# A change to a kernel

A Trainium2 kernel in raw Bass. Each change is traced through the code before it is run; then its result is given, and at the end why.

## The inputs

From the reference program:

~~~python
D_MODEL = 1024
BATCH = 1
SEQ = 256
DEPTH = 2
MIX_WIDTH = D_MODEL
POOL_WIDTH = MIX_WIDTH // 2
POOL_WINDOWS = (2, 4, 8, 16)
POOL_GROUPS = len(POOL_WINDOWS)
POOL_GC = POOL_WIDTH // POOL_GROUPS
N_HEADS = 4
QK_NOPE = 128
QK_ROPE = 64
V_HEAD = 128
QK_HEAD = QK_NOPE + QK_ROPE
MLA_WIDTH = N_HEADS * V_HEAD
Q_LORA = 384
KV_LORA = 256
ROPE_THETA = 10000.0
SOFTMAX_SCALE = 1.0 / math.sqrt(QK_HEAD)
Q_BLOCK = 128
IN_COLS = POOL_WIDTH + Q_LORA + KV_LORA + QK_ROPE
D_FF = 2816
N_SUBLAYERS = 3
EPS = 1e-6
DEPTH_2 = 1
D_MIX = D_MODEL
D_SSM = D_MIX // 2
D_ATTN = D_MIX - D_SSM
SSM_GROUP = 16
N_SSM_GROUPS = D_SSM // SSM_GROUP
SSM_STATE = 64
DT_MIN = 1e-3
DT_MAX = 1e-1
HEAD_DIM = 64
N_HEADS_2 = D_ATTN // HEAD_DIM
MOBA_BLOCK = 256
MOBA_TOPK = 3
Q_CHUNK = 16
D_FF_2 = -(-8 * D_MODEL // (3 * 256)) * 256
RMS_EPS = 1e-6
_first_inputs = second_inputs
_narrow_inputs = second_inputs
_drawn_inputs = setup_inputs
def setup_inputs(seed=0):
    out = dict(first_inputs(seed))
    for name, value in second_inputs(seed + 1).items():
        if name != "x":
            out[name + "_2"] = value
    return out
def setup_inputs(seed=0):
    import zlib
    import numpy as np
    out = dict(_drawn_inputs(seed))
    spreads = {}
    factors = {'q_a_norm': 3.371, 'ssm_a_re_2': 2.887}
    for name, (base, spread) in spreads.items():
        noise = np.random.default_rng([zlib.crc32(name.encode()), seed]).standard_normal(out[name].shape)
        drawn = base * np.exp(spread * noise) if base else spread * noise
        out[name] = __import__('jax').numpy.asarray(drawn.astype(out[name].dtype))
    for name, factor in factors.items():
        out[name] = (out[name] * factor).astype(out[name].dtype)
    return out
~~~

## The kernel

This version passes the check below. Parts that the changes do not touch are left out, as marked.

~~~python
import math
from contextlib import ExitStack
import numpy as np
import concourse.bass as bass
from concourse import mybir
F32 = mybir.dt.float32
F32R = mybir.dt.float32r
I32 = mybir.dt.int32
ALU = mybir.AluOpType
ACT = mybir.ActivationFunctionType
AX = mybir.AxisListType
P = 128
D = 1024
S = 256
TT = S // P
KC = D // P
FF = 2816
FB = FF // P
DEPTH = 2
# ... lines 20 to 23 left out
QCH, KVCH = 3, 2
# ... lines 25 to 40 left out
C_FREQ, C_SIGN, C_ARE, C_AIM, C_DT, C_ID = 0, 1, 2, 18, 34, 50
C_FOLD = C_ID + P
C_RATIO = C_FOLD + P
C_MASK = C_RATIO + 4 * PADT
C_BRE = C_MASK + 384
# ... lines 46 to 57 stand in the diff
        if n == parts - 1:
            out.append(float(np.float32(rest)))
        else:
            scale = 2.0 ** (bits - 1 - math.floor(math.log2(rest)))
            out.append(math.floor(rest * scale) / scale)
        rest -= out[-1]
    return out
class Steps:
    def __init__(self, engine, sem):
        self.engine, self.sem, self.n = engine, sem, 0
    def did(self, instruction):
        instruction.then_inc(self.sem, 1)
        self.n += 1
    def settle(self):
        self.engine.wait_ge(self.sem, self.n)
    def then(self, instruction):
        self.did(instruction)
        self.settle()
def program(nc, x_in, positions, consts, cols, rows, ada, ffn_gu, ffn_dn, mix_w, mix2_w, out):
    ctx = ExitStack()
    with ctx:
        def sem(name):
            return ctx.enter_context(nc.semaphore(name))
        def bank(name):
            return ctx.enter_context(nc.psum_tensor(name, [P, 512], F32))
# ... lines 83 to 88 left out
        hT = sb(ctx, "hT", [P, KC, S])
# ... lines 90 to 98 left out
        gate_b = sb(ctx, "gate_b", [P, D])
        cst = sb(ctx, "cst", [P, C_N])
        lc = sb(ctx, "lc", [P, L_N])
# ... lines 102 to 105 left out
        mod_raw = sb(ctx, "mod_raw", [P, 3 * DEPTH, 3 * KC])
        mods = sb(ctx, "mods", [P, 16])
        gg = sb(ctx, "gg", [P, KC])
        gs = sb(ctx, "gs", [P, KC])
# ... lines 110 to 113 left out
        mag = sb(ctx, "mag", [P, ST])
        cos1 = sb(ctx, "cos1", [P, ST])
        sin1 = sb(ctx, "sin1", [P, ST])
        cre = sb(ctx, "cre", [P, ST])
        cim = sb(ctx, "cim", [P, ST])
# ... lines 119 to 124 stand in the diff
        area = ExitStack()
        stage = sb(area, "stage", [P, STAGES, D])
        area.close()
        ecos = sb(ctx, "ecos", [P, ST, S])
        esin = sb(ctx, "esin", [P, ST, S])
        bbd = sb(ctx, "bbd", [P, 2, UT, 4, 2, 16])
        area = ExitStack()
        c_row = sb(area, "c_row", [P, D])
        area.close()
        row_b = sb(ctx, "row_b", [P, D])
# ... lines 135 to 141 left out
        pro = sb(work, "pro", [P, STAGES, D])
# ... lines 143 to 206 left out
        sig = hT[:, 0:UT, :]
        rmax2 = sb(work, "rmax2", [P, HEADS2, 2])
        negm2 = sb(work, "negm2", [P, HEADS2, 2])
        psum2, prec2 = (sp[:, r, :].rearrange("p (t h) -> p t h", t=2) for r in (5, 6))
        work.close()
        pos_i = hT[:, 3, :].bitcast(I32)
        gu_bank = [bank("gu_bank0"), bank("gu_bank1")]
        yb = [bank(f"y_bank{n}") for n in range(4)]
        tb = [bank("t_bank0"), bank("t_bank1")]
        zb = [*gu_bank, *tb]
        x_loaded, cst_loaded, masks_loaded, pos_loaded, lc_loaded, c_loaded = (
# ... lines 218 to 224 stand in the diff
        wg_loaded, rows_loaded, stored = sem("wg_loaded"), [sem("row_loaded0"), sem("row_loaded1")], sem("stored")
        dve_step, act_step, pool_step = sem("dve_step"), sem("act_step"), sem("pool_step")
        ones_set, c_ready, bbd_done = sem("ones_set"), sem("c_ready"), sem("bbd_done")
        prep_act, prep_args, prep_dve = sem("prep_act"), sem("prep_args"), sem("prep_dve")
        mod_done, gg_done = sem("mod_done"), sem("gg_done")
        x_ready, sq_done, part_done, ss_ps, rms_ready, t_ready = sem("x_ready"), sem("sq_done"), sem("part_done"), sem("ss_ps"), sem("rms_ready"), sem("t_ready")
        fsq_done, fpart_done, fss_ps, fms_ready, frms_ready, xf_ready, xf_ps, x_tok_copied = (
            sem("fsq_done"), sem("fpart_done"), sem("fss_ps"), sem("fms_ready"), sem("frms_ready"), sem("xf_ready"), sem("xf_ps"), sem("x_tok_copied"))
        x_tok_ready, tok_rooted, xn_ready, tr_ready, hT_ready = sem("x_tok_ready"), sem("tok_rooted"), sem("xn_ready"), sem("tr_ready"), sem("hT_ready")
        hT_hi_done, hT_lo_done = sem("hT_hi_done"), sem("hT_lo_done")
        gu_hi_done, gu_lo_done, dn_hi_done, dn_lo_done = sem("gu_hi_done"), sem("gu_lo_done"), sem("dn_hi_done"), sem("dn_lo_done")
        gu1_hi_half = sem("gu1_hi_half")
        gu_ps, silu_done, prod_done, act_hi_done, act_done, dn_used, y_ps = (
            sem("gu_ps"), sem("silu_done"), sem("prod_done"), sem("act_hi_done"), sem("act_done"), sem("dn_used"), sem("y_ps"))
        tile_ps, tile_out, wout_done, mix_done = sem("tile_ps"), sem("tile_out"), sem("wout_done"), sem("mix_done")
        w_hi_done, w_lo_done = sem("w_hi_done"), sem("w_lo_done")
        sq_ready, lat_ss, lat_rooted, lat_done = sem("sq_ready"), sem("lat_ss"), sem("lat_rooted"), sem("lat_done")
        kr_turned, kr_ps, kr_ready, qr_ready, diff_ready = sem("kr_turned"), sem("kr_ps"), sem("kr_ready"), sem("qr_ready"), sem("diff_ready")
        sc_ps, sm_done, negm_ready, p_ready, pn_ready = sem("sc_ps"), sem("sm_done"), sem("negm_ready"), sem("p_ready"), sem("pn_ready")
        tables_done, bb_ps, bb_done, bu_ps, bu_used, scanned, turned, states_done, c_ps, skip_done, v_used = (
            sem("tables_done"), sem("bb_ps"), sem("bb_done"), sem("bu_ps"), sem("bu_used"), sem("scanned"), sem("turned"), sem("states_done"),
            sem("c_ps"), sem("skip_done"), sem("v_used"))
        gelu_done, glu_ps, sig_done, glu_done, sq2_done, ssm_ss, ssm_rooted, mix2_done = (
            sem("gelu_done"), sem("glu_ps"), sem("sig_done"), sem("glu_done"), sem("sq2_done"), sem("ssm_ss"), sem("ssm_rooted"), sem("mix2_done"))
        sc2_ps, sm2_done, negm2_done, p2_done, pt_ps, pt_out, o_ps, o_done, o_rooted, on_done, ot_ps, kz_zero = (
            sem("sc2_ps"), sem("sm2_done"), sem("negm2_done"), sem("p2_done"), sem("pt_ps"), sem("pt_out"), sem("o_ps"), sem("o_done"),
            sem("o_rooted"), sem("on_done"), sem("ot_ps"), sem("kz_zero"))
        post_sq, post_rooted = sem("post_sq"), sem("post_rooted")
        block = ctx.enter_context(nc.Block())
        def half(b):
            return slice(512 * b, 512 * (b + 1))
        def tok(t):
            return slice(P * t, P * (t + 1))
# ... lines 258 to 264 stand in the diff
            for kind, k in MOD_ORDER:
                if q < MOD_COLS[kind]:
# ... lines 267 to 273 stand in the diff
        def split_used(l, m):
            if m < SPLITS - KC:
                q = ZT + 8
                return tile_ps, TILES * l + [*range(1, ZT + 1), ZT + 3, ZT + 6, q, q + HEADS, q + HEADS + POOLG + TT][m]
            return wout_done, (KC - 1) * l + m - (SPLITS - KC) + 1
        def split_used2(m):
            if m < 12:
                return tile_ps, TILES * DEPTH + m + 1
            if m < 15:
                return v_used, m - 11
            if m == 15:
                return tile_ps, TILES * DEPTH + 14
            return wout_done, (KC - 1) * DEPTH + m - 15
# ... lines 287 to 306 left out
        def _(sp_):
            def load_gu(g, b):
                sp_.dma_start(raw_gu[:, b, :], ffn_gu[g]).then_inc(gu_loaded[b], 16)
            def load_dn(g, b):
                sp_.dma_start(raw_dn[:, b, :], ffn_dn[g]).then_inc(dn_loaded[b], 16)
            def next_block(base, n, b):
                sp_.wait_ge(gu_lo_done, base + n + 1)
                load_gu(base + n + 2, b)
                sp_.wait_ge(dn_lo_done, base + n + 1)
# ... lines 316 to 322 left out
            def units(src, at, which, used):
                for n in which:
                    if n >= RING:
                        sp_.wait_ge(*used(n - RING))
                    sp_.dma_start(ring[:, n % RING, :], src[at + n])\
# ... lines 328 to 330 left out
                    if n == POOL_UNIT:
                        return tile_ps, TILES * l + ZT + 8 + HEADS + POOLG
                    return w_lo_done, SPLITS * l + n - (n > POOL_UNIT) + 1
                return used
            def mixer2_used(n):
# ... lines 336 to 357 stand in the diff
                first_blocks(2 * FB * l)
# ... lines 359 to 365 stand in the diff
            units(mix2_w, 0, range(RING, 19), mixer2_used)
            sp_.wait_ge(sc2_ps, HEADS2)
            for n in range(2):
                sp_.dma_start(wg[:, 2 * n:2 * n + 2, :], mix2_w[UNITS2 + n].rearrange("p (c n) -> p c n", c=2)).then_inc(wg_loaded, 16)
            units(mix2_w, 0, range(19, UNITS2), mixer2_used)
            sp_.wait_ge(o_ps, HEADS2)
            for n, to in enumerate((row_b, gate_b)):
                sp_.dma_start(to[:, :], rows[n + 1:n + 2].to_broadcast([P, D])).then_inc(rows_loaded[n], 16)
            ffn_loads(4 * FB)
            for t in range(TT):
                for b in range(2):
                    sp_.wait_ge(x_tok_ready, 2 * TT + 2 * t + b + 1)
                    sp_.dma_start(out.rearrange("(t p) d -> p t d", p=P)[:, t, half(b)], x_tok[:, t, half(b)]).then_inc(stored, 16)
            sp_.wait_ge(stored, 16 * 2 * TT)
        @block.gpsimd
        def _(pool):
            step = Steps(pool, pool_step)
            pool.memset(ones[:, :], 1.0).then_inc(ones_set, 1)
# ... lines 384 to 390 stand in the diff
            pool.wait_ge(prep_dve, 1)
            pool.wait_ge(masks_loaded, 16)
            step.did(pool.memset(bbd[:, :, :, :, :, :], 0.0))
            step.then(pool.memset(cz[:, :, :, :, :], 0.0))
            bre, bim = (cst[:, c:c + 256].rearrange("p (s h) -> p s h", h=16) for c in (C_BRE, C_BIM))
            c_re, c_im = (cst[:, c:c + 256].rearrange("p (s h) -> p s h", h=16) for c in (C_CRE, C_CIM))
# ... lines 397 to 399 left out
            for r, (fr, fi, op) in enumerate(((bre, bim, ALU.subtract), (bim, bre, ALU.add))):
# ... lines 401 to 406 left out
            for n, (src, sign) in enumerate(((c_re, 1.0), (c_im, -1.0))):
                for g in range(2):
                    rows_ = slice(64 * g, 64 * g + 64)
                    step.then(pool.tensor_scalar(cz[rows_, n, :, g, :], src[rows_], sign, None, ALU.mult))
# ... lines 411 to 413 left out
            pool.wait_ge(tile_ps, TILES * DEPTH + 3)
# ... lines 415 to 418 left out
            for s in range(ST):
# ... lines 420 to 426 left out
                pool.tensor_tensor(mc[:, s % 2, 0, :], mc[:, s % 2, 0, :], ms[:, s % 2, 1, :], ALU.subtract).then_inc(states_done, 1)
                pool.tensor_tensor(mc[:, s % 2, 1, :], mc[:, s % 2, 1, :], ms[:, s % 2, 0, :], ALU.add).then_inc(states_done, 1)
        @block.tensor
        def _(pe):
            def sums(kt):
# ... lines 432 to 440 stand in the diff
            def sums_weighted():
                pe.wait_ge(fpart_done, 1)
                for c in (0, 4, 5, 6, 7):
                    if c:
                        pe.wait_ge(fsq_done, c + 1)
                    last = pe.matmul(gu_bank[1][:, 0:S], ones[:, :], hT[:, c, :], start=c == 0, stop=c == KC - 1)
                last.then_inc(fss_ps, 1)
            def clear(bank_):
                pe.matmul(bank_[:, :], zero[:, 0:1].to_broadcast([P, P]), zero[:, 0:1].to_broadcast([P, 512]), start=True, stop=False)
            def transposes():
                for t in range(TT):
                    for c in range(KC):
                        if c % 4 == 0:
                            pe.wait_ge(xn_ready, 2 * t + c // 4 + 1)
                        last = pe.transpose(yb[c // 2][:, S * (c % 2) + P * t:S * (c % 2) + P * (t + 1)], xn[:, t, tok(c)], ident)
# ... lines 456 to 468 left out
            def by_chunk(kt, targets):
                for c in range(KC):
                    pe.wait_ge(hT_hi_done, KC * kt + c + 1)
                    if c < KC - 1:
# ... lines 473 to 476 left out
                        pe.wait_ge(hT_lo_done, KC * kt + c + 1)
                        for to, w, _, _, _ in targets:
                            pe.matmul(to, w(c)[0], hT_lo[:, c, :], start=False, stop=False)
                    else:
                        pe.wait_ge(hT_lo_done, KC * kt + c + 1)
# ... lines 482 to 485 left out
            def ffn(f, pair):
# ... lines 487 to 541 left out
                kt = 3 * (f // 2) + 2 * (f % 2)
# ... lines 543 to 567 left out
            def mixer(l):
# ... lines 569 to 613 left out
                for g, sums in enumerate((sumA[:, 0], sumB[:, 0], sumA[:, 2], sumB[:, 2])):
                    to = tile_bank()
                    pe.matmul(to[:, 0:S], ring[:, POOL_UNIT % RING, tok(g)], sums[:, PADT:PADT + S], start=True, stop=True).then_inc(tile_ps, 1)
# ... lines 617 to 656 left out
                def head_out(h, turned_at):
# ... lines 658 to 660 left out
                    pe.matmul(to[:, P:S], v[:, 1, tok(h)], pT[:, h, S:S + P], start=False, stop=True).then_inc(tile_ps, 1)
# ... lines 662 to 675 left out
                w_last = mix_chunk(KC - 1)
                for dc in range(KC):
                    if dc >= 3:
                        last = w_out_part(KC - 2, w, dc)
                        if dc == KC - 1:
# ... lines 681 to 693 stand in the diff
                    clear(bank_)
                ffn(2 * l + 1, True)
                sums(3 * l + 3)
                if l < DEPTH - 1:
                    pe.wait_ge(prod_done, FB * (2 * l + 2))
                    pe.wait_ge(rms_ready, 3 * l + 4)
                    for bank_ in gu_bank:
                        clear(bank_)
            sums_weighted()
            base = TILES * DEPTH
            pe.wait_ge(bbd_done, 1)
            pe.wait_ge(x_ready, KC * NORMS)
            for r in range(2):
                for u in range(UT):
                    last = pe.transpose(yb[2 + r][:, tok(u)], bbd[:, r, u, :, :, :].rearrange("p j g h -> p (j g h)"), ident)
                last.then_inc(bb_ps, 1)
            def col_tile(n):
# ... lines 711 to 714 left out
                product(zb[n % 4][:, 0:S], split_unit(DEPTH, n)).then_inc(tile_ps, 1)
# ... lines 716 to 851 left out
        def _(act):
# ... lines 853 to 856 left out
            def squares(kt):
                for c in range(KC):
                    if kt:
                        act.wait_ge(x_ready, KC * (kt - 1) + c + 1)
                    else:
                        act.wait_ge(x_loaded, 16)
                    act.activation(sq_x[:, c, :], x[:, c, :], ACT.Square).then_inc(sq_done, 1)
                    if kt == NORMS:
                        act.activation(hT[:, c, :], x[:, c, :], ACT.Square, scale=lc[:, B_FIN + c:B_FIN + c + 1]).then_inc(fsq_done, 1)
            def root(kt):
                act.wait_ge(ss_ps, kt + 1)
                act.activation(rmsT[:, :], ss_bank(kt), ACT.Sqrt, bias=eps, scale=1.0 / D).then_inc(rms_ready, 1)
            def shifted(kt):
                act.wait_ge(mod_done, kt + 1)
                for c in range(KC):
                    act.wait_ge(t_ready, KC * kt + c + 1)
                    act.activation(hT_hi[:, c, :], hT[:, c, :], ACT.Identity, bias=mods[:, KC + c:KC + c + 1]).then_inc(hT_hi_done, 1)
            def tok_norm():
                for t in range(TT):
# ... lines 876 to 881 left out
                    act.activation(rms[:, t:t + 1], b, ACT.Sqrt, bias=a, scale=1.0 / D).then_inc(tok_rooted, 1)
            def tok_scaled(gain):
                def hi(n):
                    act.activation(hT_hi[:, ht_step(n), :], hT[:, ht_step(n), :], ACT.Copy).then_inc(hT_hi_done, 1)
# ... lines 886 to 909 left out
            def split_block0(f):
                act.wait_ge(gu_loaded[0], 8 * FB * f + 16)
                act.activation(gu_hi[:, 0, :, :, :].rearrange("p h c n -> p (h c n)"), raw_gu[:, 0, :], ACT.Copy).then_inc(gu_hi_done, 1)
# ... lines 913 to 916 left out
            def ffn(f, before_last=None):
# ... lines 918 to 928 left out
                def silu(n):
# ... lines 930 to 933 left out
                    act.activation(sg[:, b, :], gu_bank[b][:, 0:S], ACT.Silu).then_inc(silu_done, 1)
# ... lines 935 to 947 left out
            def mixer(l):
# ... lines 949 to 988 left out
                for g in range(POOLG):
                    mixed(g, scale=lc[:, L_PSC + g:L_PSC + g + 1])
# ... lines 991 to 1004 left out
                    if h == 2:
                        split(l, SPLITS - KC + SLOTS + 3)
                    mixed(POOLG + h - 1)
                mixed(POOLG + HEADS - 1)
# ... lines 1009 to 1016 stand in the diff
            act.wait_ge(prep_args, 1)
            act.activation(mag[:, :], sp[:, 1, :], ACT.Exp).then_inc(prep_act, 1)
            for to, arg in ((sin1, sp[:, 3, :]), (cos1, sp[:, 4, :]), (sinT, hT[:, 0, :]), (cosT, hT[:, 1, :])):
# ... lines 1020 to 1029 stand in the diff
                split(l, 0)
                split(l, 1)
                act.wait_ge(dn_used, (FB - 1) * 2 * l + FB - 2)
                split(l, 2)
                table(ACT.Sqrt)
                squares(3 * l + 1)
                root(3 * l + 1)
                shifted(3 * l + 1)
                mixer(l)
                split_block0(2 * l + 1)
                split_block1(2 * l + 1)
                squares(3 * l + 2)
                root(3 * l + 2)
                shifted(3 * l + 2)
                if l < DEPTH - 1:
                    ffn(2 * l + 1, lambda: split_block0(2 * l + 2))
                    split_block1(2 * l + 2)
                else:
# ... lines 1048 to 1052 left out
                    act.wait_ge(lc_loaded, 16 * DEPTH + 16)
# ... lines 1054 to 1059 left out
            act.activation(ma[:, 1, :], ma[:, 0, :], ACT.Sqrt, bias=eps, scale=1.0 / D).then_inc(frms_ready, 1)
            for c in range(KC):
                act.wait_ge(t_ready, KC * NORMS + c + 1)
                act.activation(hT_hi[:, c, :], hT[:, c, :], ACT.Copy).then_inc(hT_hi_done, 1)
# ... lines 1064 to 1123 left out
            for e in range(UT):
                act.wait_ge(glu_ps, e + 1)
                act.activation(sig[:, e, :], yb[e][:, 0:S], ACT.Sigmoid, bias=lc[:, B_GLU + e:B_GLU + e + 1]).then_inc(sig_done, 1)
# ... lines 1127 to 1136 left out
            def post_norm(n, banks):
                for t in range(TT):
# ... lines 1139 to 1147 left out
                    act.activation(rms[:, t:t + 1], b, ACT.Sqrt, bias=a, scale=1.0 / D).then_inc(post_rooted, 1)
# ... lines 1149 to 1157 left out
        def _(dve):
            step = Steps(dve, dve_step)
            summing = Steps(dve, mod_step)
            def turn_into(r, r_cos, angle, tmp):
                pi = 3.1415925
                step.then(dve.tensor_scalar(tmp, angle, 1 / TWO_PI, ROUND, ALU.mult, ALU.add))
                step.then(dve.tensor_scalar(tmp, tmp, -ROUND, None, ALU.add))
                for n, piece in enumerate(split_two_pi(4, 9)):
                    step.then(dve.scalar_tensor_tensor(r, tmp, -piece, r if n else angle, ALU.mult, ALU.add))
                step.then(dve.tensor_scalar(r, r, pi, -pi, ALU.min, ALU.max))
                step.then(dve.tensor_scalar(tmp, r, math.pi / 2, -TWO_PI, ALU.is_gt, ALU.mult))
                step.then(dve.scalar_tensor_tensor(r_cos, r, math.pi / 2, tmp, ALU.add, ALU.add))
                return dve.tensor_scalar(r_cos, r_cos, pi, -pi, ALU.min, ALU.max)
            def column(q):
                kind, k, at = piece_of(q)
                if q < PRO:
                    dve.wait_ge(pro_loaded[q], 16)
                else:
                    dve.wait_ge(ada_loaded[q % STAGES], 16 * ((q - PRO) // STAGES + 1))
                to = at + (MOD_COLS["m"] if kind == "g" else 0)
                summing.did(dve.scalar_tensor_tensor(mod_slot(q), mod_slot(q), 1.0, c_row[:, :], ALU.mult, ALU.mult, accum_out=mod_raw[:, k, to:to + 1]))
# ... lines 1179 to 1191 stand in the diff
                step.then(dve.tensor_tensor(gg[:, :], mod_raw[:, k, 2 * KC:3 * KC], lc[:, at:at + KC], ALU.add))
                dve.tensor_scalar(gg[:, :], gg[:, :], 1.0 if m == 1 else 0.5, None, ALU.mult).then_inc(gg_done, 1)
            def partial(kt, n):
                a, b = ((0, 1), (2, 3), (0, 2))[n]
                if n < 2:
                    dve.wait_ge(sq_done, KC * kt + b + 1)
                else:
                    step.settle()
                last = dve.tensor_tensor(sq_x[:, a, :], sq_x[:, a, :], sq_x[:, b, :], ALU.add)
                if n < 2:
                    step.did(last)
                else:
                    last.then_inc(part_done, 1)
            def partial_weighted(n):
# ... lines 1206 to 1208 left out
                else:
                    step.settle()
                last = dve.tensor_tensor(hT[:, a, :], hT[:, a, :], hT[:, b, :], ALU.add)
# ... lines 1212 to 1215 left out
            def root(kt):
                dve.wait_ge(rms_ready, kt + 1)
                step.then(dve.reciprocal(rstdT[:, :], rmsT[:, :]))
            def scaled(kt, c, by):
                dve.scalar_tensor_tensor(hT[:, c, :], x[:, c, :], gs[:, c:c + 1], by, ALU.mult, ALU.mult).then_inc(t_ready, 1)
            def shifted_lo(kt, c):
                dve.wait_ge(hT_hi_done, KC * kt + c + 1)
# ... lines 1223 to 1237 left out
            def tok_scaled(gain):
                def whole(j):
                    dve.wait_ge(tr_ready, j + 1)
                    for c in (2 * j, 2 * j + 1):
                        dve.tensor_scalar(hT[:, c, :], yb[j][:, S * (c % 2):S * (c % 2 + 1)], gain[:, c:c + 1], None, ALU.mult).then_inc(hT_ready, 1)
                def lo(n):
                    dve.wait_ge(hT_hi_done, HT_TOK + n + 1)
                    chunks = ht_step(n)
                    dve.tensor_tensor(hT_lo[:, chunks, :], hT[:, chunks, :], hT_hi[:, chunks, :].bitcast(F32), ALU.subtract).then_inc(hT_lo_done, 1)
# ... lines 1247 to 1261 left out
            def split_block0(f):
                split_gu(FB * f, 0)
# ... lines 1264 to 1269 left out
            def ffn(f, pair, beside, before_last, between):
# ... lines 1271 to 1274 left out
                def product(n):
                    b = n % 2
                    dve.wait_ge(silu_done, base + n + 1)
                    dve.tensor_tensor(prod[:, b, :], sg[:, b, :], gu_bank[b][:, S:2 * S], ALU.mult).then_inc(prod_done, 1)
# ... lines 1279 to 1306 left out
            def residual(k):
                dve.wait_ge(gg_done, k + 1)
                for c in range(KC):
                    dve.wait_ge(y_ps, KC * k + bank_full(c, k % 3 == 1))
                    dve.scalar_tensor_tensor(x[:, c, :], y_part(c, k % 3 == 1), gg[:, c:c + 1], x[:, c, :], ALU.mult, ALU.add).then_inc(x_ready, 1)
# ... lines 1312 to 1322 left out
            def mixer(l):
                base = TILES * l
                dve.wait_ge(masks_loaded, 16)
                def lo(m):
                    split(l, m, m + (m >= POOL_UNIT))
                def root(a):
                    dve.wait_ge(lat_rooted, 2 * l + a + 1)
                    step.then(dve.reciprocal(lat_rms[:, a, :], lat_rms[:, a, :]))
                def latent(a):
                    first, count, at = ((0, QCH, L_QN), (QCH, KVCH, L_KVN))[a]
# ... lines 1333 to 1353 left out
                sums = (sumA[:, 0], sumB[:, 0], sumA[:, 2], sumB[:, 2])
# ... lines 1355 to 1376 left out
                def masked(h):
                    dve.wait_ge(sc_ps, HEADS * l + h + 1)
                    dve.tensor_tensor(pm[:, h, :], zb[(ZT + 18 + h) % 4][:, 0:384], mask, ALU.add).then_inc(sm_done, 1)
# ... lines 1380 to 1388 left out
                def mixed(c):
                    dve.wait_ge(tile_out, base + (ZT + 8 + HEADS + c + 1 if c < POOLG else TILES - (5, 3, 1, 0)[c - POOLG]))
                    dve.tensor_tensor(hT_lo[:, c, :], hT[:, c, :], hT_hi[:, c, :].bitcast(F32), ALU.subtract).then_inc(mix_done, 1)
# ... lines 1392 to 1425 left out
                    if h == 1:
                        lo(18)
                lo(19)
                lo(20)
                lo(21)
# ... lines 1431 to 1446 stand in the diff
                step.did(dve.tensor_tensor(nr, mag[:, :], cos1[:, :], ALU.mult))
                step.did(dve.tensor_tensor(li, mag[:, :], sin1[:, :], ALU.mult))
                step.did(dve.tensor_tensor(den, a_re, a_re, ALU.mult))
                step.did(dve.tensor_tensor(sp[:, 3, :], a_im, a_im, ALU.mult))
                step.then(dve.tensor_scalar(sinT[:, :], sinT[:, :], cst[:, C_SIGN:C_SIGN + 1], None, ALU.mult))
                step.did(dve.tensor_scalar(nr, nr, -1.0, None, ALU.add))
                step.then(dve.tensor_tensor(den, den, sp[:, 3, :], ALU.add))
                step.did(dve.reciprocal(den, den))
                step.did(dve.tensor_tensor(sp[:, 3, :], nr, a_re, ALU.mult))
                step.did(dve.tensor_tensor(sp[:, 4, :], li, a_im, ALU.mult))
                step.did(dve.tensor_tensor(sp[:, 5, :], li, a_re, ALU.mult))
                step.then(dve.tensor_tensor(sp[:, 6, :], nr, a_im, ALU.mult))
                step.did(dve.tensor_tensor(sp[:, 3, :], sp[:, 3, :], sp[:, 4, :], ALU.add))
                step.then(dve.tensor_tensor(sp[:, 5, :], sp[:, 5, :], sp[:, 6, :], ALU.subtract))
                step.did(dve.tensor_tensor(cre[:, :], sp[:, 3, :], den, ALU.mult))
                dve.tensor_tensor(cim[:, :], sp[:, 5, :], den, ALU.mult).then_inc(prep_dve, 1)
# ... lines 1463 to 1503 left out
            def first_beside(l):
                first = first_col("g", 3 * l)
                def beside(n):
                    if l == 0 and n == 0:
                        coefficients()
                    if n:
                        at = first + 2 * (n - 1) + n // 2
                        for q in range(at, at + 2 + n % 2):
                            column(q)
# ... lines 1513 to 1515 left out
            def second_beside(l):
                first = first_col("g", 3 * l + 2)
                def beside(n):
                    if 1 <= n <= (12 if l == 0 else 4):
                        for q in range(2):
                            column(first + 2 * (n - 1) + q)
                    elif l == 1 and n > 4:
                        tables(n - 5)
                    if n == 13:
# ... lines 1525 to 1544 stand in the diff
            for h in range(2):
                split_block1(0, h)
            def modulation(l, m):
                gains(l, m)
                shifts(l, m)
            def next_layer(l):
                split_block0(2 * l)
                modulation(l, 0)
            def final_gains():
                dve.wait_ge(lc_loaded, 16 * DEPTH + 16)
                step.did(dve.tensor_tensor(gs[:, :], lc[:, B_FIN:B_FIN + KC], lc[:, B_MIX:B_MIX + KC], ALU.mult))
            for l in range(DEPTH):
# ... lines 1557 to 1586 left out
            def mix_lo(c):
                dve.wait_ge(hT_hi_done, KC * NORMS + c + 1)
                dve.tensor_tensor(hT_lo[:, c, :], hT[:, c, :], hT_hi[:, c, :].bitcast(F32), ALU.subtract).then_inc(hT_lo_done, 1)
# ... lines 1590 to 1597 left out
            for c in range(KC):
                dve.scalar_tensor_tensor(x[:, c, :], x[:, c, :], lc[:, B_FIN + c:B_FIN + c + 1], rstdT[:, :], ALU.mult, ALU.mult).then_inc(xf_ready, 1)
# ... lines 1600 to 1603 left out
            def skip(u):
                dve.wait_ge(c_ps, 4 * u + 4)
                dve.scalar_tensor_tensor(y2[:, u, :], u2[:, u, :], lc[:, B_SKIP + u:B_SKIP + u + 1], yb[2 + u % 2][:, 0:S],
                                         ALU.mult, ALU.add).then_inc(skip_done, 1)
# ... lines 1608 to 1647 left out
            def mix_halves(c):
                pair = slice(c, c + 2)
                step.then(dve.tensor_copy(hT_hi[:, pair, :], hT[:, pair, :]))
                dve.tensor_tensor(hT_lo[:, pair, :], hT[:, pair, :], hT_hi[:, pair, :].bitcast(F32), ALU.subtract).then_inc(mix2_done, 1)
# ... lines 1652 to 1691 left out
def tiles_of(w):
    return w.reshape(KC, P, -1, P).transpose(2, 1, 0, 3)
def columns(v):
    return np.asarray(v).reshape(-1, P).T
def kernel(**inputs):
    import concourse.bacc as bacc
    from concourse.bass_utils import run_bass_kernel_spmd
    a = {k: np.asarray(v) for k, v in inputs.items()}
    f32 = np.float32
    def ffn_weights(kind):
        first = [a[f"ffn{n}_w_{kind}"][l] for l in range(DEPTH) for n in (1, 2)]
        return [*first, a[f"w_{kind}_2"][0]]
    gu = np.empty((NFFN, FB, P, 2, KC, P), f32)
    dn = np.empty((NFFN, FB, P, D), f32)
    for f, (g, u, d) in enumerate(zip(*map(ffn_weights, ("gate", "up", "down")))):
        gu[f, :, :, 0], gu[f, :, :, 1], dn[f] = tiles_of(g), tiles_of(u), d.reshape(FB, P, D)
    ada = []
    for kind, k in MOD_ORDER:
# ... lines 1710 to 1716 stand in the diff
    q_cols = np.arange(HEADS * 192).reshape(HEADS, 192)
    rope = q_cols[:, 128:]
    q_cols = np.concatenate([q_cols[:, :128].ravel(), rope.ravel(), np.roll(rope, 32, 1).ravel()])
    kv_cols = np.arange(HEADS * 256).reshape(HEADS, 2, P).transpose(1, 0, 2).ravel()
    mix = np.zeros((DEPTH, UNITS, P, D), f32)
    for l in range(DEPTH):
        mix[l, :ZT] = tiles_of(a["w_in"][l][:, z_cols]).reshape(ZT, P, D)
        q = a["w_q_b"][l][:, q_cols].reshape(QCH, P, 8, P).transpose(1, 2, 0, 3).reshape(P, QCH, D)
        mix[l, ZT:ZT + QCH] = q.transpose(1, 0, 2)
        kv = a["w_kv_b"][l][:, kv_cols].reshape(KVCH, P, 2, HEADS, P)
        mix[l, ZT + QCH] = kv[:, :, 0].transpose(1, 2, 0, 3).reshape(P, D)
        mix[l, POOL_UNIT + 1] = kv[:, :, 1].transpose(1, 0, 2, 3).reshape(P, D)
        mix[l, POOL_UNIT, :, :512] = a["pool_w"][l].transpose(1, 0, 2).reshape(P, 512)
        mix[l, UNITS - KC:] = a["w_out"][l].reshape(KC, P, D)
    mix = mix.reshape(DEPTH * UNITS, P, D)
    w_in = a["w_in_2"][0]
    mix2 = np.empty((UNITS2 + 2, P, D), f32)
    mix2[:12] = tiles_of(w_in[:, :1536]).reshape(12, P, D)
    mix2[12:16] = w_in[:, 1536:].reshape(4, 2, P, 512).transpose(0, 2, 1, 3).reshape(4, P, D)
    mix2[16:UNITS2] = np.roll(a["w_out_2"][0].reshape(KC, P, D), UT, 0)
    mix2[UNITS2:] = a["w_glu_2"][0].reshape(2, 2, P, 512).transpose(0, 2, 1, 3).reshape(2, P, D)
    consts = np.zeros((P, C_N), f32)
    consts[:, C_FREQ] = np.tile((1.0 / (f32(10000.0) ** (np.arange(0, 64, 2, dtype=f32) / f32(64)))).astype(f32), 4)
    consts[:, C_SIGN] = np.tile(np.repeat([-1.0, 1.0], 32), 2)
    consts[:, C_ARE:C_ARE + ST] = columns(a["ssm_a_re_2"][0])
    consts[:, C_AIM:C_AIM + ST] = columns(a["ssm_a_im_2"][0])
    consts[:, C_DT:C_DT + ST] = columns(np.repeat(a["ssm_log_dt_2"][0], 64))
    for g in range(POOLG):
        w = 2 ** (g + 1)
        consts[:, C_RATIO + PADT * g:C_RATIO + PADT * (g + 1)] = w / np.minimum(np.arange(PADT) + 1, w)
    tri = np.where(np.arange(P)[:, None] >= np.arange(P)[None, :], 0.0, MASKED)
    consts[:, C_MASK:C_MASK + P] = consts[:, C_MASK + S:C_MASK + S + P] = tri
    consts[:, C_ID:C_ID + P] = np.eye(P)
    consts[:, C_FOLD:C_FOLD + P] = np.tile(np.eye(P // 2), (2, 2))
# ... lines 1751 to 1757 stand in the diff
            cols[l, :, L_ADA + 24 * m:L_ADA + 24 * m + 24] = columns(b[m, [1, 0, 2]])
        for m, name in enumerate(("ffn1_norm", "mix_norm", "ffn2_norm")):
            cols[l, :, L_NORM + KC * m:L_NORM + KC * (m + 1)] = columns(a[name][l])
        cols[l, :, L_PSC:L_PSC + 4] = columns(a["pool_scale"][l])
        cols[l, :, L_QN:L_QN + QCH] = columns(a["q_a_norm"][l])
        cols[l, :, L_KVN:L_KVN + KVCH] = columns(a["kv_a_norm"][l])
    for at, name in ((B_MIX, "g_pre_mix_2"), (B_FFN, "g_pre_ffn_2"), (B_SSM, "g_ssm_out_2"), (B_ATT, "g_attn_out_2"), (B_GLU, "b_glu_2"), (B_SKIP, "ssm_d_2"), (B_FIN, None)):
        got = columns(a[name][0] if name else a["final_norm"])
        cols[DEPTH, :, at:at + got.shape[1]] = got
    rows = np.stack([a["c"][0], a["g_post_mix_2"][0], a["g_post_ffn_2"][0]])
    nc = bacc.Bacc("TRN2", target_bir_lowering=False, num_devices=1)
    arrays = {
        "x_in": a["x"][0].T, "positions": a["positions"], "consts": consts, "cols": cols, "rows": rows, "ada": ada,
        "ffn_gu": gu.reshape(NFFN * FB, P, 2 * KC * P), "ffn_dn": dn.reshape(NFFN * FB, P, D), "mix_w": mix, "mix2_w": mix2,
    }
    arrays = {k: np.ascontiguousarray(v) for k, v in arrays.items()}
    aps = [nc.dram_tensor(k, v.shape, mybir.dt.from_np(v.dtype), kind="ExternalInput").ap() for k, v in arrays.items()]
    out = nc.dram_tensor("x_out", (S, D), F32, kind="ExternalOutput").ap()
# ... lines 1776 to 1778 left out
~~~

## The check

Each version is built for the chip and then run in the instruction-level simulator with its race detector on. The run must end, and the outputs must be finite and agree with the reference within bounds. A version can fail by a data race, a semaphore race, a deadlock, NaN or inf, wrong values, a read of memory that it has not written, or a refusal by the build. The simulator fills memory that was never written with NaN and refuses most reads of bytes that still belong to an earlier tile.

## Change 1, to the kernel above

~~~diff
--- before.py
+++ after.py
@@ -46,12 +46,14 @@
 C_BIM, C_CRE, C_CIM = C_BRE + 256, C_BRE + 512, C_BRE + 768
 C_N = C_BRE + 1024
 L_ADA, L_NORM, L_PSC, L_QN, L_KVN, L_N = 0, 72, 96, 100, 103, 105
+L_C = L_N
 B_MIX, B_FFN, B_SSM, B_ATT, B_GLU, B_SKIP, B_FIN = 0, 8, 16, 20, 24, 28, 32
 MOD_ORDER = (("m", 0), ("g", 0), ("m", 1), ("m", 2), ("g", 1), ("g", 2), ("m", 3), ("g", 3), ("m", 4), ("m", 5), ("g", 4), ("g", 5))
 MOD_COLS = {"m": 16, "g": 8}
 COLS = 144
 STAGES = 8
 PRO = 16
+PRO_ORDER = (0, 1, 4, 5, 2, 3, 6, 7)
 def split_two_pi(parts, bits):
     rest, out = TWO_PI, []
     for n in range(parts):
@@ -119,6 +121,7 @@
         cz = sb(ctx, "cz", [P, 2, ST, 2, 16])
         sp = sb(ctx, "sp", [P, 8, ST])
         wpow = sp
+        c_act = cz[:, 0, 0, 0, 0:KC]
         ident = cst[:, C_ID:C_ID + P]
         fold = cst[:, C_FOLD:C_FOLD + P]
         mask = cst[:, C_MASK:C_MASK + 384]
@@ -218,7 +221,7 @@
             sem("x_loaded"), sem("cst_loaded"), sem("masks_loaded"), sem("pos_loaded"), sem("lc_loaded"), sem("c_loaded"))
         pro_loaded = [sem(f"pro_loaded{n}") for n in range(PRO)]
         ada_loaded = [sem(f"ada_loaded{n}") for n in range(STAGES)]
-        mod_step = sem("mod_step")
+        mod_step, shift_ps = sem("mod_step"), sem("shift_ps")
         gu_loaded = [sem("gu_loaded0"), sem("gu_loaded1")]
         dn_loaded = [sem("dn_loaded0"), sem("dn_loaded1")]
         unit_loaded = [sem(f"unit_loaded{n}") for n in range(RING)]
@@ -258,7 +261,7 @@
         def half_block(h):
             return slice(KC * P * h, KC * P * (h + 1))
         def mod_slot(q):
-            return pro[:, q, :] if q < STAGES else stage[:, q % STAGES, :]
+            return pro[:, PRO_ORDER[q], :] if q < STAGES else stage[:, q % STAGES, :]
         def first_col(kind, k):
             return sum(MOD_COLS[a] for a, _ in MOD_ORDER[:MOD_ORDER.index((kind, k))])
         def piece_of(q):
@@ -267,7 +270,7 @@
                     return kind, k, q
                 q -= MOD_COLS[kind]
         def summed_at(kind, k):
-            return first_col(kind, k) + MOD_COLS[kind]
+            return first_col(kind, k) + MOD_COLS[kind] - KC
         def unit_loaded_at(mixer, n):
             slot = n % RING
             return unit_loaded[slot], 16 * (-(-(UNITS - slot) // RING) * mixer + n // RING + 1)
@@ -336,22 +339,22 @@
                 return w_lo_done, SPLITS * DEPTH + n + 1
             def columns_of(q):
                 sp_.dma_start(mod_slot(q), ada[q]).then_inc(pro_loaded[q], 16)
-            sp_.dma_start(cst[:, 0:C_RATIO], consts[:, 0:C_RATIO]).then_inc(cst_loaded, 16)
             sp_.dma_start(c_row[:, :], rows[0:1].to_broadcast([P, D])).then_inc(c_loaded, 16)
+            sp_.dma_start(c_act, cols[0, :, L_C:L_C + KC]).then_inc(c_loaded, 16)
+            sp_.dma_start(cst[:, 0:C_ID], consts[:, 0:C_ID]).then_inc(cst_loaded, 16)
             sp_.dma_start(pos_i, positions.to_broadcast([P, S])).then_inc(pos_loaded, 16)
-            sp_.dma_start(lc[:, :], cols[0]).then_inc(lc_loaded, 16)
+            sp_.dma_start(lc[:, :], cols[0, :, 0:L_N]).then_inc(lc_loaded, 16)
             for q in range(STAGES):
                 columns_of(q)
-            sp_.dma_start(x[:, :, :], x_in.rearrange("(c p) s -> p c s", p=P)).then_inc(x_loaded, 16)
-            for q in range(STAGES, STAGES + 4):
-                columns_of(q)
-            load_gu(0, 0)
-            for q in range(STAGES + 4, PRO):
-                columns_of(q)
+                columns_of(STAGES + q)
+                if q == 2:
+                    sp_.dma_start(x[:, :, :], x_in.rearrange("(c p) s -> p c s", p=P)).then_inc(x_loaded, 16)
+                elif q == 3:
+                    load_gu(0, 0)
             load_gu(1, 1)
             for g in range(2):
                 load_dn(g, g)
-            sp_.dma_start(cst[:, C_RATIO:C_N], consts[:, C_RATIO:C_N]).then_inc(masks_loaded, 16)
+            sp_.dma_start(cst[:, C_ID:C_N], consts[:, C_ID:C_N]).then_inc(masks_loaded, 16)
             for l in range(DEPTH):
                 ffn_loads(2 * FB * l)
                 units(mix_w, UNITS * l, range(RING), mixer_used(l))
@@ -359,7 +362,7 @@
                 units(mix_w, UNITS * l, range(RING, UNITS), mixer_used(l))
                 ffn_loads(2 * FB * l + FB)
                 sp_.wait_ge(gg_done, 3 * l + 3)
-                sp_.dma_start(lc[:, :], cols[l + 1]).then_inc(lc_loaded, 16)
+                sp_.dma_start(lc[:, :], cols[l + 1, :, 0:L_N]).then_inc(lc_loaded, 16)
                 if l == DEPTH - 1:
                     units(mix2_w, 0, range(RING), mixer2_used)
                 first_blocks(2 * FB * l + FB)
@@ -384,7 +387,10 @@
             pool.memset(tiny[:, 0:1], EPS).then_inc(ones_set, 1)
             pool.memset(zero[:, :].bitcast(F32), 0.0).then_inc(ones_set, 1)
             def fetch(q):
-                pool.wait_ge(mod_step, q - STAGES + 1)
+                if q < PRO + STAGES:
+                    pool.wait_ge(shift_ps, q - PRO + 1)
+                else:
+                    pool.wait_ge(mod_step, q - STAGES + 1 - KC)
                 pool.dma_start(stage[:, q % STAGES, :], ada[q]).then_inc(ada_loaded[q % STAGES], 16)
             for q in range(PRO, 96):
                 fetch(q)
@@ -432,9 +438,10 @@
                 to = ss_bank(kt)
                 if kt and kt % 3 != 2:
                     pe.wait_ge(prod_done, FB * (2 * (kt // 3) + (kt % 3 > 0)) - 1)
-                pe.wait_ge(part_done, kt + 1)
-                for c in (0, 4, 5, 6, 7):
-                    if c:
+                if kt:
+                    pe.wait_ge(part_done, kt)
+                for c in (0, 4, 5, 6, 7) if kt else range(KC):
+                    if c or not kt:
                         pe.wait_ge(sq_done, KC * kt + c + 1)
                     last = pe.matmul(to, ones[:, :], sq_x[:, c, :], start=c == 0, stop=c == KC - 1)
                 last.then_inc(ss_ps, 1)
@@ -681,13 +688,21 @@
                             last.then_inc(wout_done, 1)
                     w_out_part(KC - 1, w_last, dc, dc % 2 == 1).then_inc(y_ps, 1)
             pe.wait_ge(ones_set, 3)
-            pe.wait_ge(cst_loaded, 16)
-            sums(0)
+            pe.wait_ge(c_ready, 2)
+            clear(gu_bank[1])
+            for n in range(KC):
+                pe.wait_ge(pro_loaded[STAGES + n], 16)
+                for c in range(KC):
+                    last = pe.matmul(gu_bank[1][:, c:c + 1], mod_slot(STAGES + n)[:, tok(c)], c_act[:, n:n + 1], start=False, stop=n == KC - 1 and c == KC - 1)
+                last.then_inc(shift_ps, 1)
+                if n == 4:
+                    sums(0)
             pe.wait_ge(rms_ready, 1)
             clear(gu_bank[0])
             for l in range(DEPTH):
                 ffn(2 * l, l > 0)
                 sums(3 * l + 1)
+                pe.wait_ge(masks_loaded, 16)
                 mixer(l)
                 sums(3 * l + 2)
                 for bank_ in gu_bank:
@@ -1009,8 +1024,9 @@
                 assert seen[0] == TILES
                 table(ACT.Sqrt)
                 split(l, SPLITS - 1)
-            act.wait_ge(c_loaded, 16)
+            act.wait_ge(c_loaded, 32)
             act.activation(c_row[:, :], c_row[:, :], ACT.Silu).then_inc(c_ready, 1)
+            act.activation(c_act, c_act, ACT.Silu).then_inc(c_ready, 1)
             act.wait_ge(cst_loaded, 16)
             act.activation(sp[:, 0, :], cst[:, C_DT:C_DT + ST], ACT.Exp).then_inc(prep_act, 1)
             act.wait_ge(ones_set, 2)
@@ -1020,10 +1036,11 @@
                 act.activation(to[:, :], arg, ACT.Sin).then_inc(prep_act, 1)
             table(ACT.Sqrt)
             squares(0)
-            act.wait_ge(mod_step, STAGES)
+            act.wait_ge(mod_step, 4)
             split_block0(0)
             root(0)
             shifted(0)
+            act.wait_ge(mod_step, STAGES)
             split_block1(0)
             for l in range(DEPTH):
                 ffn(2 * l)
@@ -1179,13 +1196,18 @@
             def gains(l, m):
                 k, at = 3 * l + m, L_ADA + 3 * KC * m
                 dve.wait_ge(lc_loaded, 16 * l + 16)
-                dve.wait_ge(mod_step, first_col("m", k) + KC)
+                dve.wait_ge(mod_step, first_col("m", k) + KC if k == 0 else first_col("m", k))
                 step.then(dve.tensor_tensor(mods[:, 0:KC], mod_raw[:, k, 0:KC], lc[:, at:at + KC], ALU.add))
                 step.did(dve.scalar_tensor_tensor(gs[:, :], mods[:, 0:KC], 1.0, lc[:, L_NORM + KC * m:L_NORM + KC * m + KC], ALU.add, ALU.mult))
             def shifts(l, m):
                 k, at = 3 * l + m, L_ADA + 3 * KC * m + KC
-                dve.wait_ge(mod_step, summed_at("m", k))
-                dve.tensor_tensor(mods[:, KC:2 * KC], mod_raw[:, k, KC:2 * KC], lc[:, at:at + KC], ALU.add).then_inc(mod_done, 1)
+                if k:
+                    dve.wait_ge(mod_step, summed_at("m", k))
+                    raw = mod_raw[:, k, KC:2 * KC]
+                else:
+                    dve.wait_ge(shift_ps, KC)
+                    raw = gu_bank[1][:, 0:KC]
+                dve.tensor_tensor(mods[:, KC:2 * KC], raw, lc[:, at:at + KC], ALU.add).then_inc(mod_done, 1)
             def gate(l, m):
                 k, at = 3 * l + m, L_ADA + 3 * KC * m + 2 * KC
                 dve.wait_ge(mod_step, summed_at("g", k))
@@ -1431,16 +1453,17 @@
                 for c in range(POOLG, KC):
                     mixed(c)
                 lo(22)
-            dve.wait_ge(cst_loaded, 16)
             a_re, a_im = cst[:, C_ARE:C_ARE + ST], cst[:, C_AIM:C_AIM + ST]
-            dve.wait_ge(prep_act, 1)
-            step.did(dve.tensor_tensor(sp[:, 1, :], a_re, sp[:, 0, :], ALU.mult))
-            step.then(dve.tensor_tensor(sp[:, 2, :], a_im, sp[:, 0, :], ALU.mult))
-            step.did(turn_into(sp[:, 3, :], sp[:, 4, :], sp[:, 2, :], sp[:, 5, :]))
-            dve.wait_ge(pos_loaded, 16)
-            step.then(dve.tensor_copy(hT[:, 4, :], pos_i))
-            step.then(dve.tensor_scalar(hT[:, 2, :], hT[:, 4, :], cst[:, C_FREQ:C_FREQ + 1], None, ALU.mult))
-            turn_into(hT[:, 0, :], hT[:, 1, :], hT[:, 2, :], hT[:, 5, :]).then_inc(prep_args, 1)
+            def turns():
+                dve.wait_ge(cst_loaded, 16)
+                dve.wait_ge(prep_act, 1)
+                step.did(dve.tensor_tensor(sp[:, 1, :], a_re, sp[:, 0, :], ALU.mult))
+                step.then(dve.tensor_tensor(sp[:, 2, :], a_im, sp[:, 0, :], ALU.mult))
+                step.did(turn_into(sp[:, 3, :], sp[:, 4, :], sp[:, 2, :], sp[:, 5, :]))
+                dve.wait_ge(pos_loaded, 16)
+                step.then(dve.tensor_copy(hT[:, 4, :], pos_i))
+                step.then(dve.tensor_scalar(hT[:, 2, :], hT[:, 4, :], cst[:, C_FREQ:C_FREQ + 1], None, ALU.mult))
+                turn_into(hT[:, 0, :], hT[:, 1, :], hT[:, 2, :], hT[:, 5, :]).then_inc(prep_args, 1)
             def coefficients():
                 dve.wait_ge(prep_act, 6)
                 nr, li, den = sp[:, 0, :], sp[:, 1, :], sp[:, 2, :]
@@ -1525,20 +1548,20 @@
                         gate(l, 2)
                 return beside
             dve.wait_ge(c_ready, 1)
-            for q in range(12):
+            column(0)
+            turns()
+            for q in range(1, 4):
                 column(q)
-            for n in range(3):
-                partial(0, n)
-            column(12)
-            column(13)
+            split_block0(0)
+            column(4)
+            column(5)
+            root(0)
+            column(6)
+            column(7)
+            gains(0, 0)
             dve.wait_ge(prep_act, 6)
-            gains(0, 0)
-            root(0)
             for c in range(KC):
                 scaled(0, c, rstdT[:, :])
-            split_block0(0)
-            column(14)
-            column(15)
             shifts(0, 0)
             for c in range(KC):
                 shifted_lo(0, c)
@@ -1710,7 +1733,7 @@
         l, m = divmod(k, 3)
         w = a["ada_w"][l].T.reshape(9, KC, P, D)
         for part in (3 * m + 1, 3 * m) if kind == "m" else (3 * m + 2,):
-            ada += list(w[part])
+            ada += list(w[part]) if len(ada) != KC else list(a["ada_w"][0][:, 0:D].reshape(KC, P, D))
     ada = np.stack(ada)
     kr = np.arange(1152, 1216)
     z_cols = np.concatenate([np.arange(512, 1152), np.arange(512), kr, np.roll(kr, 32)])
@@ -1751,7 +1774,8 @@
     for at, name, order in ((C_BRE, "ssm_b_re_2", None), (C_BIM, "ssm_b_im_2", None), (C_CRE, "ssm_c_re_2", 1), (C_CIM, "ssm_c_im_2", 1)):
         w = a[name][0].transpose(0, 2, 1) if order else a[name][0]
         consts[:, at:at + 256] = w.reshape(ST, P, 16).transpose(1, 0, 2).reshape(P, 256)
-    cols = np.zeros((DEPTH + 1, P, L_N), f32)
+    cols = np.zeros((DEPTH + 1, P, L_N + KC), f32)
+    cols[0, :, L_C:L_C + KC] = columns(a["c"][0])
     for l in range(DEPTH):
         b = a["ada_b"][l].reshape(3, 3, D)
         for m in range(3):
~~~

### Trace

1. Hunks in order.
- Constants: adds `L_C = L_N`, `PRO_ORDER`.
- Buffers: `c_act` is `cz[:, 0, 0, 0, 0:KC]`, 8 of that row's 16 elements.
- Semaphores: new `shift_ps`.
- `mod_slot`: slots of `pro` are permuted for q below 8.
- `summed_at`: less KC.
- SP: loads reordered. `cst` is split at C_ID, `c_act` joins `c_loaded`, and `lc` comes from columns 0:L_N.
- Pool `fetch`: two kinds of wait.
- PE `sums`: at kt 0 all eight `sq_x` chunks are summed directly, and `part_done` counts one fewer.
- PE start: the shift is computed by matmuls into `gu_bank[1]`, with `sums(0)` in the middle. A `masks_loaded` wait comes before `mixer`.
- ACT: a second Silu, and `mod_step` waits of 4 and then 8.
- DVE `gains`/`shifts`: new counts, and a PSUM source for k = 0.
- DVE start: `turns()` is wrapped, and columns, split, root, gains and scaled are reordered.
- Host: `ada` entries 8..15 take a different layout; `cols` is widened.

2. Do the counts of `mod_step` still line up? Columns 0..7 give 1..8, and 8..15 are no longer summed. Column 16 gives 9, so column q gives q-7. `fetch(24)` reuses the slot of 16 and waits 24-8+1-8 = 9, which matches. `fetch(95)` reuses 87 and waits 80 = 87-7. `fetch(16)` reuses stage slot 0, read by PE at n = 0, and waits `shift_ps` 1; `fetch(23)` waits 8. `gains` at k = 0 waits 8, and later k wait `first_col`, which is the old count less 8. These agree.

3. Is the shift value right? Host entry 8+n holds rows n*128+p of `ada_w[0][:, 0:D]`, the first ninth, which the old code took as `w[part]` with part 0. `len(ada) != KC` fails only at the second part of ("m", 0). The matmul takes `mod_slot(8+n)[:, tok(c)]` as the stationary operand and `c_act[:, n:n+1]` as the moving one. `columns(a["c"][0])` puts c[n*128+p] at [p, n]. Column c of the bank therefore receives shift[c*128+p], the layout `mods[:, KC+c]` needs.

4. Can `sums(0)` at n = 4 destroy the open accumulation in `gu_bank[1]`? The Trainium skill's PSUM page says a starting matmul clears the written bits of its whole bank. The definition of `ss_bank` is left out. At kt = 1 the wait is `prod_done` 21, which covers block 20, in `gu_bank[0]`; and `clear(gu_bank[0])` follows the wait on `rms_ready` 1. Both place ss_bank(0) in bank 0. On the printed lines the groups do not meet.

5. Who next writes `gu_bank[1]` after DVE reads it in `shifts`? Block 1 of `ffn(0)`. ACT's `split_block1(0)` comes after `shifted(0)`, which waits `mod_done`, raised by that very read. PE's waits inside `ffn` are left out, but block 0's chunks wait `hT_hi_done`, also after `mod_done`, and precede block 1. Ordered.

6. Does the memset of `cz` on Pool meet PE's reads of `c_act`? Pool runs `fetch(23)`, waiting `shift_ps` 8, before the memset. All eight groups of matmuls are then complete. `c_act` is written by DMA, with `c_loaded` 32 covering both transfers, then by Silu, and PE waits `c_ready` 2. That closes.

7. Does splitting a block at `mod_step` 4 overwrite unread columns? The aliasing of `pro` is left out; its 8 slots equal `gu_hi` plus `gu_lo` in size if each holds two blocks, and order 0,1,4,5 fits the first block's halves. DVE's low half follows `gu_hi_done` by the pattern, which follows four columns. Nothing printed contradicts it.

8. Is there a cycle at the start? ACT waits `prep_args`, which `turns()` gives after column 0. PE waits `sq_done`, which ACT gives before its `mod_step` wait. DVE's `root(0)` waits ACT's root, which follows mod_step 4 and `ss_ps`. SP issues all these loads without waits. No cycle shows.

9. Does the moved `root(0)` carry a wait away from something? In `gains` the last line is `step.did(dve.scalar_tensor_tensor(gs[:, :], ...))`, which increments `dve_step` but does not wait. In the old order `gains(0, 0)` was followed by `root(0)`, whose `step.then(dve.reciprocal(rstdT...))` waits for `dve_step` to reach a count that includes the write of `gs`. In the new order:
 - `root(0)` settles at some count N.
 - `column(6)`, `column(7)` use `summing`, not `step`.
 - `gains(0, 0)`: `mods` is written with `step.then`, reaching N+1. Then `gs` is written with `step.did`, reaching N+2, with no wait for N+2.
 - `dve.wait_ge(prep_act, 6)` waits on ACT's table work only.
 - `scaled(0, 0, rstdT)` reads `gs[:, 0:1]` as a pointer scalar.
 The body of `scaled` is printed and has no wait. So the first `scaled` reads `gs` directly after its writer on the same engine.

10. Does queue order cover it? The Trainium skill's VectorE page says the drain does not make a same-engine read-after-write safe. It measured a [P,1] statistic used as the next op's scalar operand as stale in every trial. `prep_act` 6 is raised by ACT after `prep_args`, independently of `gs`. It cannot stand in for `dve_step`. For c = 1..7 there is likewise no wait. Nothing orders write and read, so this is a race on `gs` on every schedule. At this point `gs` has no earlier printed writer, so a stale read would also be of unwritten bytes; the missing order is the root and is what the detector meets.

11. Remaining places. `part_done` is raised for kt at least 1 only, and PE waits kt, which agrees. `ident` is first needed in `mixer`, after `masks_loaded`. `mods[:, KC:]` is handed to ACT by `mod_done`. The DVE add takes one PSUM input and one SBUF input, which is legal.

12. Weighing. Counts, layout, banks and deadlock all close on the printed lines, with `ss_bank` and the `pro` aliases unseen. The one certain fault is the lost settle between writing `gs` in `gains(0, 0)` and reading it in `scaled(0, c)`. The forecast is a data race reported at the first `scaled`.

Verdict before the run: it fails with a data race (chance of passing: 4 in 100).

### Result

The version failed with a data race.

~~~text
RaceCondition: Single-core race (core 0)
READ(gs) without proper synchronization with prior op WRITE(gs) which is DVE instruction #36, but this READ is only synchronized with DVE instructions through #35.
Prior Instruction I-13602 : DVE TensorScalarPtr wait:S[dve_step]>=25 out=[dt.float32@gs_set:[[8, 128], [1, 8]]] in=[dt.float32@mods_set:[[16, 128], [1, 8]], 1, dt.float32@lc_set+72:[[105, 128], [1, 8]]] op0=AluOpType.add reverse0=False op1=AluOpType.mult reverse1=False apply_transpose=False is_tensor_scalar_addr=False is_scalar_tensor_tensor=True is_tensor_tensor_scan=False negate_second_output=False  update:S[dve_step]++1
Current Instruction I-13604 : DVE TensorScalarPtr wait:S[prep_act]>=6 out=[dt.float32@hT_set:[[2048, 128], [1, 256]]] in=[dt.float32@x_set:[[2048, 128], [1, 256]], dt.float32@gs_set:[[8, 128], [1, 1]], dt.float32@rstdT_set:[[256, 128], [1, 256]]] op0=AluOpType.mult reverse0=False op1=AluOpType.mult reverse1=False apply_transpose=False is_tensor_scalar_addr=False is_scalar_tensor_tensor=True is_tensor_tensor_scan=False negate_second_output=False  update:S[t_ready]++1
~~~

## Trying a fix

Steps 9 and 10 found this fault. I-13602, the `step.did` write of `gs` in `gains(0, 0)`, waits `dve_step` 25 and raises it to 26; I-13604, the first `scaled`, waits only `prep_act` 6. A repair can supply the wait for 26.

~~~diff
--- before.py
+++ after.py
@@ -1561,4 +1561,5 @@
             gains(0, 0)
             dve.wait_ge(prep_act, 6)
+            step.settle()
             for c in range(KC):
                 scaled(0, c, rstdT[:, :])
~~~

`step.settle()` waits for the last counted DVE step, which is the write of `gs`, before any of the eight reads. The count is already issued by earlier instructions on the same engine, so no deadlock or changed total follows. `root(0)` keeps its early place. The remaining risk is a second fault that the race hid: the left-out aliases of `pro`, the bank chosen by `ss_bank`, or the PSUM shift values. The printed orders support all three. Chance of passing: 82 in 100.

The patched version passed the check.

The pass confirms that `step.settle()` supplies the missing order, and the patch cures the fault, though the patched version was not run on a chip. The last counted DVE step there is the write of `gs`, so no surplus step is waited for. The change stays whole. Ending `gains` with `step.then` would mend it too, but would add the wait to every later call. The aliases of `pro` and the definition of `ss_bank` are left out, so the printed orders fit what the try assumed of them but do not establish it.

## Why change 1 failed

The message and the Trainium skill's VectorE page both show that queue order is not enough: in this check, a DVE instruction that reads what an earlier one wrote needs a semaphore wait or an explicit drain. Before the change, `root(0)` directly after `gains(0, 0)` gave that wait through its `step.then`.

A chip could be harmed too, not run here: the page measured a `[P,1]` result of `tensor_reduce`, used as the next op's scalar operand with no semaphore between, as stale in every trial; the `[P, 8]` write of `gs` is a similar case, not the measured one. The first `scaled` directly follows the writer; for later `c` an op stands between, which that page says removed the staleness.

The trace in hindsight. The forecast of a data race at the first `scaled` was right, and step 9 decided it, with step 10 ruling out queue order. Step 4 inferred the bank of `ss_bank(0)` from waits, and step 7 guessed at the `pro` aliases, both on left-out lines; step 5 also left PE's waits inside `ffn` unseen. The patched version passes with one added line, so in the simulator no check failed on the counts, banks, layout or startup order of steps 2 to 8. That settles nothing about the chip.

To carry over. When a call that happens to settle is moved ahead of another on the same engine, list which earlier unsettled writes its wait covered, and check that each reader still has a wait reaching the writer's count.
